# Splitting three of the expert-row gathers into two partition ranges, with staged copies of the trailing indices

A Trainium2 kernel in raw Bass, reviewed for correctness before it was run.

## The reference

~~~python
import math
import jax, jax.numpy as jnp
from jax import lax
import numpy as np
D_MODEL = 1024
BATCH = 1
SEQ = 128
DEPTH = 1
DEC_BATCH = 1
DEC_SEQ = 128
PAST_LEN = 128
GRID_W = 64
EPS = 1e-6
SSM_WIDTH = D_MODEL // 2
SSM_GROUP = 16
SSM_GROUPS = SSM_WIDTH // SSM_GROUP
SSM_STATE = 64
MLA_HEADS = 8
QK_NOPE = 64
QK_ROPE = 32
V_DIM = 64
Q_RANK = 384
KV_RANK = 256
MLA_WIDTH = MLA_HEADS * V_DIM
MIX_WIDTH = SSM_WIDTH + MLA_WIDTH
IN_WIDTH = SSM_WIDTH + Q_RANK + KV_RANK + QK_ROPE
IN_SPLITS = (SSM_WIDTH, SSM_WIDTH + Q_RANK, SSM_WIDTH + Q_RANK + KV_RANK)
ROPE_BASE = 10000.0
Q_BLOCK = 128
N_KEYS = 128
N_EXPERTS = N_KEYS * N_KEYS
PEER_HEADS = 8
PEER_TOPK = 16
KEY_DIM = 128
TOKEN_BLOCK = 128
kernel_name = "hymba_s5_mla_peer_prefix_dit"
F32 = jnp.float32
def rmsnorm(x, g):
    xf = x.astype(F32)
    y = xf * lax.rsqrt(jnp.mean(xf * xf, axis=-1, keepdims=True) + EPS)
    return (y * g.astype(F32)).astype(x.dtype)
def modulation(cvec, w_mod, b_mod):
    m = jax.nn.silu(cvec) @ w_mod + b_mod
    return jnp.split(m[..., None, :], 6, axis=-1)
def modulate(x, g, shift, scale):
    return rmsnorm(x, g) * (1 + scale) + shift
def axial_rope_tables(n_tokens):
    n_rows = n_tokens // GRID_W
    rows = jnp.repeat(jnp.arange(n_rows, dtype=F32), GRID_W)
    cols = jnp.tile(jnp.arange(GRID_W, dtype=F32), n_rows)
    half = QK_ROPE // 2
    inv_freq = 1.0 / (ROPE_BASE ** (jnp.arange(0, half, 2, dtype=F32) / half))
    ang_r = rows[:, None] * inv_freq
    ang_c = cols[:, None] * inv_freq
    ang = jnp.concatenate([ang_r, ang_r, ang_c, ang_c], axis=-1)
    return jnp.cos(ang), jnp.sin(ang)
def apply_rope(x, cos, sin):
    xs = x.reshape(x.shape[:-1] + (2, 2, QK_ROPE // 4))
    rot = jnp.stack([-xs[..., 1, :], xs[..., 0, :]], axis=-2).reshape(x.shape)
    return (x * cos + rot * sin).astype(x.dtype)
def cmul(ar, ai, br, bi):
    return ar * br - ai * bi, ar * bi + ai * br
def s5_discretise(lam_re, lam_im, log_dt):
    dt = jnp.exp(log_dt.astype(F32))[:, None]
    lr, li = lam_re.astype(F32), lam_im.astype(F32)
    mag = jnp.exp(lr * dt)
    ab_re, ab_im = mag * jnp.cos(li * dt), mag * jnp.sin(li * dt)
    den = lr * lr + li * li
    f_re, f_im = cmul(ab_re - 1.0, ab_im, lr / den, -li / den)
    return ab_re, ab_im, f_re, f_im
def s5_combine(e1, e2):
    a1r, a1i, b1r, b1i = e1
    a2r, a2i, b2r, b2i = e2
    ar, ai = cmul(a2r, a2i, a1r, a1i)
    br, bi = cmul(a2r, a2i, b1r, b1i)
    return ar, ai, br + b2r, bi + b2i
def s5_scan(uf, b_re, b_im, lam_re, lam_im, log_dt, h0, reverse):
    ab_re, ab_im, f_re, f_im = s5_discretise(lam_re, lam_im, log_dt)
    bu_re = jnp.einsum('btgp,gnp->btgn', uf, b_re.astype(F32))
    bu_im = jnp.einsum('btgp,gnp->btgn', uf, b_im.astype(F32))
    bu_re, bu_im = cmul(f_re, f_im, bu_re, bu_im)
    if h0 is not None:
        h_re0, h_im0 = cmul(ab_re, ab_im, h0[0].astype(F32), h0[1].astype(F32))
        edge = -1 if reverse else 0
        bu_re = bu_re.at[:, edge].add(h_re0)
        bu_im = bu_im.at[:, edge].add(h_im0)
    a_re = jnp.broadcast_to(ab_re, bu_re.shape)
    a_im = jnp.broadcast_to(ab_im, bu_im.shape)
    _, _, h_re, h_im = lax.associative_scan(s5_combine, (a_re, a_im, bu_re, bu_im),
                                            reverse=reverse, axis=1)
    return h_re, h_im
def s5_mixer(u, p, h0_state):
    B, T, _ = u.shape
    uf = u.astype(F32).reshape(B, T, SSM_GROUPS, SSM_GROUP)
    y = uf * p['ssm_d'].astype(F32).reshape(SSM_GROUPS, SSM_GROUP)
    finals = []
    for d, reverse in ((0, False), (1, True)):
        init = None if h0_state is None else (h0_state[:, d, 0], h0_state[:, d, 1])
        h_re, h_im = s5_scan(uf, p['ssm_b_re'][d], p['ssm_b_im'][d], p['ssm_lam_re'][d],
                             p['ssm_lam_im'][d], p['ssm_log_dt'][d], init, reverse)
        y = y + (jnp.einsum('btgn,gpn->btgp', h_re, p['ssm_c_re'][d].astype(F32))
                 - jnp.einsum('btgn,gpn->btgp', h_im, p['ssm_c_im'][d].astype(F32)))
        edge = 0 if reverse else -1
        finals.append(jnp.stack([h_re[:, edge], h_im[:, edge]], axis=1))
    state = jnp.stack(finals, axis=1)
    yg = jax.nn.gelu(y.reshape(B, T, SSM_WIDTH))
    out = yg * jax.nn.sigmoid(yg @ p['w_glu'].astype(F32))
    return out.astype(u.dtype), state.astype(u.dtype)
def attend(q, k, v):
    B, T, H, dk = q.shape
    dv = v.shape[-1]
    nb = T // Q_BLOCK
    qb = q.reshape(B, nb, Q_BLOCK, H, dk).transpose(1, 0, 2, 3, 4)
    scale = dk ** -0.5
    def one_block(qblk):
        s = jnp.einsum('bqhd,bshd->bhqs', qblk, k).astype(F32) * scale
        w = jax.nn.softmax(s, axis=-1).astype(v.dtype)
        return jnp.einsum('bhqs,bshd->bqhd', w, v)
    o = lax.map(one_block, qb)
    return o.transpose(1, 0, 2, 3, 4).reshape(B, T, H * dv)
def peer(h, w_query, sub_keys, u_table, v_table):
    B, T, D = h.shape
    x = h.reshape(B * T, D)
    q = (x @ w_query).reshape(-1, PEER_HEADS, 2, KEY_DIM)
    s = jnp.einsum('nhid,hikd->nhik', q, sub_keys).astype(F32)
    top_s, top_i = lax.top_k(s, PEER_TOPK)
    cand_s = (top_s[..., 0, :, None] + top_s[..., 1, None, :]).reshape(-1, PEER_HEADS, PEER_TOPK * PEER_TOPK)
    cand_i = (top_i[..., 0, :, None] * N_KEYS + top_i[..., 1, None, :]).reshape(-1, PEER_HEADS, PEER_TOPK * PEER_TOPK)
    best_s, pos = lax.top_k(cand_s, PEER_TOPK)
    idx = jnp.take_along_axis(cand_i, pos, axis=-1)
    g = jax.nn.softmax(best_s, axis=-1)
    nblk = x.shape[0] // TOKEN_BLOCK
    def one_block(args):
        xb, ib, gb = args
        act = jax.nn.gelu(jnp.einsum('nd,nhkd->nhk', xb, u_table[ib]).astype(F32)) * gb
        return jnp.einsum('nhk,nhkd->nd', act.astype(xb.dtype), v_table[ib])
    out = lax.map(one_block, (x.reshape(nblk, TOKEN_BLOCK, D),
                              idx.reshape(nblk, TOKEN_BLOCK, PEER_HEADS, PEER_TOPK),
                              g.reshape(nblk, TOKEN_BLOCK, PEER_HEADS, PEER_TOPK)))
    return out.reshape(B, T, D)
def trunk_layer(x, cvec, p, rope=None, ctx=None):
    B, T, _ = x.shape
    sh1, sc1, g1, sh2, sc2, g2 = modulation(cvec, p['w_mod'], p['b_mod'])
    h = modulate(x, p['norm1'], sh1, sc1)
    u, c_q, c_kv, k_rope = jnp.split(h @ p['w_in'], IN_SPLITS, axis=-1)
    ssm_out, ssm_state = s5_mixer(u, p, None if ctx is None else ctx[2])
    q = (rmsnorm(c_q, p['q_norm']) @ p['w_uq']).reshape(B, T, MLA_HEADS, QK_NOPE + QK_ROPE)
    ckv = rmsnorm(c_kv, p['kv_norm'])
    if ctx is None:
        ckv_all, krope_all = ckv, k_rope
    else:
        cos, sin = rope
        q = jnp.concatenate([q[..., :QK_NOPE],
                             apply_rope(q[..., QK_NOPE:], cos[:, None, :], sin[:, None, :])], axis=-1)
        ckv_all = jnp.concatenate([ctx[0].astype(ckv.dtype), ckv], axis=1)
        krope_all = jnp.concatenate([ctx[1].astype(k_rope.dtype), apply_rope(k_rope, cos, sin)], axis=1)
    S = ckv_all.shape[1]
    k_nope = (ckv_all @ p['w_uk']).reshape(B, S, MLA_HEADS, QK_NOPE)
    v = (ckv_all @ p['w_uv']).reshape(B, S, MLA_HEADS, V_DIM)
    k = jnp.concatenate([k_nope, jnp.broadcast_to(krope_all[:, :, None, :], (B, S, MLA_HEADS, QK_ROPE))], axis=-1)
    attn = attend(q, k, v)
    mix = jnp.concatenate([ssm_out, attn], axis=-1) @ p['w_out']
    x = x + g1 * mix
    h2 = modulate(x, p['norm2'], sh2, sc2)
    x = x + g2 * peer(h2, p['w_query'], p['sub_keys'], p['u_table'], p['v_table'])
    return x, ckv, k_rope, ssm_state
def setup_inputs(seed: int = 0) -> dict:
    key = jax.random.key(seed)
    ks = list(jax.random.split(key, 40))
    cnt = [0]
    def nk():
        cnt[0] += 1
        return ks[cnt[0] - 1]
    def nrm(shape, s):
        return s * jax.random.normal(nk(), shape, F32)
    L, G, N, P, D = DEPTH, SSM_GROUPS, SSM_STATE, SSM_GROUP, D_MODEL
    return {
        'x_prompt': nrm((BATCH, SEQ, D), 1.0),
        'x_sample': nrm((DEC_BATCH, DEC_SEQ, D), 1.0),
        'c': nrm((DEC_BATCH, D), 1.0),
        'cache_ckv': nrm((DEC_BATCH, L, PAST_LEN, KV_RANK), 1.0),
        'cache_krope': nrm((DEC_BATCH, L, PAST_LEN, QK_ROPE), 1.0),
        'state_ssm': nrm((DEC_BATCH, L, 2, 2, G, N), 0.5),
        'c_ctx': nrm((D,), 1.0),
        'w_mod': nrm((L, D, 6 * D), 0.5 * D ** -0.5),
        'b_mod': nrm((L, 6 * D), 0.02),
        'norm1': 1.0 + nrm((L, D), 0.02),
        'w_in': nrm((L, D, IN_WIDTH), D ** -0.5),
        'ssm_lam_re': -0.5 + nrm((L, 2, G, N), 0.01),
        'ssm_lam_im': jnp.pi * jnp.arange(N, dtype=F32) + nrm((L, 2, G, N), 0.01),
        'ssm_log_dt': jax.random.uniform(nk(), (L, 2, G), F32, math.log(1e-3), math.log(1e-1)),
        'ssm_b_re': nrm((L, 2, G, N, P), (2 * P) ** -0.5),
        'ssm_b_im': nrm((L, 2, G, N, P), (2 * P) ** -0.5),
        'ssm_c_re': nrm((L, 2, G, P, N), (2 * N) ** -0.5),
        'ssm_c_im': nrm((L, 2, G, P, N), (2 * N) ** -0.5),
        'ssm_d': nrm((L, SSM_WIDTH), 1.0),
        'w_glu': nrm((L, SSM_WIDTH, SSM_WIDTH), SSM_WIDTH ** -0.5),
        'q_norm': 1.0 + nrm((L, Q_RANK), 0.02),
        'w_uq': nrm((L, Q_RANK, MLA_HEADS * (QK_NOPE + QK_ROPE)), Q_RANK ** -0.5),
        'kv_norm': 1.0 + nrm((L, KV_RANK), 0.02),
        'w_uk': nrm((L, KV_RANK, MLA_HEADS * QK_NOPE), KV_RANK ** -0.5),
        'w_uv': nrm((L, KV_RANK, MLA_HEADS * V_DIM), KV_RANK ** -0.5),
        'w_out': nrm((L, MIX_WIDTH, D), MIX_WIDTH ** -0.5),
        'norm2': 1.0 + nrm((L, D), 0.02),
        'w_query': nrm((L, D, PEER_HEADS * 2 * KEY_DIM), D ** -0.5),
        'sub_keys': nrm((L, PEER_HEADS, 2, N_KEYS, KEY_DIM), KEY_DIM ** -0.5),
        'u_table': nrm((L, N_EXPERTS, D), D ** -0.5),
        'v_table': nrm((L, N_EXPERTS, D), 0.5),
        'final_norm': 1.0 + nrm((D,), 0.02),
    }
def reference(x_prompt, x_sample, c, cache_ckv, cache_krope, state_ssm, c_ctx,
              w_mod, b_mod, norm1, w_in, ssm_lam_re, ssm_lam_im, ssm_log_dt,
              ssm_b_re, ssm_b_im, ssm_c_re, ssm_c_im, ssm_d, w_glu, q_norm, w_uq,
              kv_norm, w_uk, w_uv, w_out, norm2, w_query, sub_keys, u_table, v_table,
              final_norm):
    cos, sin = axial_rope_tables(x_sample.shape[1])
    yp, ys = x_prompt, x_sample
    ckv_list, krope_list, ssm_list = [], [], []
    for l in range(DEPTH):
        p = {
            'w_mod': w_mod[l], 'b_mod': b_mod[l], 'norm1': norm1[l], 'w_in': w_in[l],
            'ssm_lam_re': ssm_lam_re[l], 'ssm_lam_im': ssm_lam_im[l], 'ssm_log_dt': ssm_log_dt[l],
            'ssm_b_re': ssm_b_re[l], 'ssm_b_im': ssm_b_im[l], 'ssm_c_re': ssm_c_re[l],
            'ssm_c_im': ssm_c_im[l], 'ssm_d': ssm_d[l], 'w_glu': w_glu[l],
            'q_norm': q_norm[l], 'w_uq': w_uq[l], 'kv_norm': kv_norm[l], 'w_uk': w_uk[l],
            'w_uv': w_uv[l], 'w_out': w_out[l], 'norm2': norm2[l], 'w_query': w_query[l],
            'sub_keys': sub_keys[l], 'u_table': u_table[l], 'v_table': v_table[l],
        }
        yp, ckv_l, krope_l, ssm_l = trunk_layer(yp, c_ctx, p)
        ckv_list.append(ckv_l)
        krope_list.append(krope_l)
        ssm_list.append(ssm_l)
        ys, _, _, _ = trunk_layer(ys, c, p, rope=(cos, sin),
                                  ctx=(cache_ckv[:, l], cache_krope[:, l], state_ssm[:, l]))
    y_prompt = rmsnorm(yp, final_norm)
    y_sample = rmsnorm(ys, final_norm)
    new_ckv = jnp.stack(ckv_list, axis=1)
    new_krope = jnp.stack(krope_list, axis=1)
    new_ssm = jnp.stack(ssm_list, axis=1)
    return (y_prompt, y_sample, new_ckv, new_krope, new_ssm)
_drawn_inputs = setup_inputs
def setup_inputs(seed=0):
    import zlib
    import numpy as np
    out = dict(_drawn_inputs(seed))
    spreads = {}
    factors = {'cache_ckv': 2.805,
     'cache_krope': 4.693,
     'norm1': 2.883,
     'ssm_lam_re': 4.461,
     'q_norm': 8.0,
     'kv_norm': 3.133,
     'norm2': 4.052,
     'final_norm': 2.902}
    for name, (base, spread) in spreads.items():
        noise = np.random.default_rng([zlib.crc32(name.encode()), seed]).standard_normal(out[name].shape)
        drawn = base * np.exp(spread * noise) if base else spread * noise
        out[name] = __import__('jax').numpy.asarray(drawn.astype(out[name].dtype))
    for name, factor in factors.items():
        out[name] = (out[name] * factor).astype(out[name].dtype)
    return out
~~~

## The kernel before

This version passed the check below.

Parts that the change does not touch are left out, as marked.

~~~python
import math
from contextlib import ExitStack
import numpy as np
import concourse.bass as bass
from concourse import mybir
F32 = mybir.dt.float32
U32 = mybir.dt.uint32
ALU = mybir.AluOpType
ACT = mybir.ActivationFunctionType
AX = mybir.AxisListType
P = 128
G = 2
D = 1024
KD = D // P
EPS = 1e-6
SSM = 512
SG, SN, SP_ = 32, 64, 16
TILES = SG * SN // P
DT = 2 * TILES
NC = SSM // P
STEP = 4
CHUNKS = P // STEP
SL = CHUNKS + 1
POWERS = 10
QR, KVR, ROPE, NOPE, VD = 384, 256, 32, 64, 64
QKV = QR + ROPE + KVR
HEADS = 8
QK = NOPE + ROPE
SCALE = QK ** -0.5
PH, TOPK, NKEYS = 8, 16, 128
HI = PH * 2
PICKS = PH * TOPK
BATCH = 4
NB = PICKS // BATCH
NU = G * NB
DEEP = 12
SLOTS = 16
UNITS = 8
UP = PICKS * G // UNITS
PAGE = 2048
MAGIC = 12582912.0
INV_2PI = 1.0 / (2.0 * math.pi)
C1 = 6.28125
C2 = 2.0 * math.pi - C1
LOW = -3.0e38
TWO_PI = 6.283185
LATE, LATE2, SPARE = 16, 17, 18
RING = 4096
PAGES = [(f"mod0.{k}", (0, 1, 2, 3, 4, 5, 0, 1)[k]) for k in range(8)]
PAGES += [("in_u.0", 2), ("in_u.1", 3), ("qkv.0", 4), ("qkv.1", 5), ("qkv.2", 0), ("mod1.0", 1), ("uq", 6), ("ukv", 7)]
PAGES += [(f"mod1.{k}", 1 + k % 3) for k in range(1, 8)] + [("glu", 3), ("out0.1", 1)]
PAGES += [("mod2a.0", 15), ("out1.1", 14), ("out0.0", 2), ("mod2a.1", 8), ("out1.0", 13), ("mod2a.2", 9), ("mod2a.3", 15), ("query0.0", 8), ("query0.1", 9)]
PAGES += [(f"mod2b.{i}", (15, 3)[i % 2]) for i in range(4)]
PAGES += [("query1.0", LATE2), ("query1.1", LATE), ("query2.0", 1), ("query2.1", 14), ("query3.0", 8), ("query3.1", 9)]
ORDER = {name: n for n, (name, _) in enumerate(PAGES)}
SCORED = [0, 0, 1, 2, 4, 5, 3, 6, 7]
BY_TANH = [28, 29, 30, 31]
LAST = PICKS * G - 1
CUBE, ROOT = 0.044715, math.sqrt(2.0 / math.pi)
FIRST_SEARCH = [15, 16, 17, 18, 20, 21, 22, 24, 25, 27]
SEARCH = {2: (54, 1), 3: (77, 2)} | {u: (32 * u - 30, 2) for u in range(4, 8)}
def row_plan():
    free = [SPARE, 15, 3, 4, 5, 2, 13]
    arriving = {11: 0, 45: 15, 54: 6, 55: 7, 89: 1, 90: 14, 97: 8}
    rows, before, uses, queue = [], [], [], [(p, None) for p in free]
    count = {}
    for pick in range(PICKS * G):
        if pick in arriving:
            queue.insert(0, (arriving[pick], None))
        page_, prior = queue.pop(0)
        rows.append(page_)
        before.append(prior)
        count[page_] = count.get(page_, 0) + 1
        uses.append(count[page_])
        if pick - 2 in ADDED:
            queue.append((rows[pick - 2], pick - 2))
        if pick not in ADDED and (page_ != 15 or pick >= 45):
            queue.append((page_, pick))
    return rows, before, uses
ADDED = [2, 5, 9, 13] + list(range(41, 96, 4))
def summed_rank(pick):
    return pick + 1 - added_rank(pick)
def added_rank(pick):
    return sum(p <= pick for p in ADDED)
def bank_plan():
    order = [("mq0", 5), ("xT_0_0", 6), ("xT_0_1", 7), ("xT_1_0", 0), ("xT_1_1", 1), ("mcol", 4), ("W_0_0", 2), ("W_0_1", 3),
             ("W_1_0", 5), ("W_1_1", 4), ("u_0", 6), ("u_1", 7), ("u_2", 2), ("u_3", 3),
             ("W_2_0", 4), ("W_2_1", 5), ("cq_0", 6), ("kv_0", 7), ("W_3_0", 2), ("W_3_1", 3), ("mq1", 3), ("K", 4)]
    five = [2, 6, 7, 1, 0]
    names = ["cqT_0", "ckvT_0", "q_0_0", "q_0_1", "k0", "v0", "qT_0_0", "qT_0_1", "kT_0_0", "kT_0_1", "s_0_0", "s_0_1"]
    order += [(n, five[i % 5]) for i, n in enumerate(names)]
    order += [("pT_0_0", 7), ("pT_0_1", 1), ("row_g1_0_0", 0), ("row_g1_0_1", 6), ("glu0", 4), ("at0", 2)]
    order += [("mix_0_0", 0), ("mix_0_1", 7), ("mq2a", 3), ("mcs", 1), ("mcc", 2), ("glu1", 6), ("cq_1", 4), ("kv_1", 5),
              ("h2T_0_0", 1), ("h2T_0_1", 2), ("mq2b", 3), ("qry_0_0a", 6), ("sc_0_0a", 7), ("qry_0_0b", 1), ("sc_0_0b", 2),
              ("hlast", 7), ("back_0_0", 6), ("back_0_1", 7), ("mix_1_0", 2), ("mix_1_1", 6)]
    four = [7, 4, 5, 3]
    names = ["cqT_1", "ckvT_1", "q_1_0", "q_1_1", "qry_0_1", "k1", "sc_0_1", "k2", "v1", "v2", "kT_1_0", "kT_1_1", "kT_2_0", "kT_2_1",
# ... lines 98 to 100 left out
             "row_g2_0_0", "row_g2_0_1", "row_g2_1_0", "row_g2_1_1"]
    order += [(n, four[i % 4]) for i, n in enumerate(names)]
    order += [(f"acc_{g}_{h}", 2 * g + h) for g in range(G) for h in range(2)]
    plan, uses = {}, [0] * 8
# ... lines 105 to 108 left out
VEC = {"sh1": 0, "sc1": 1, "g1": 2, "sh2": 3, "sc2": 4, "g2": 5}
CONSTS = [("ccol", KD * G), ("lam", 3 * DT), ("h0", 4 * DT), ("dcol", NC), ("n1col", KD), ("n2col", KD), ("qncol", 3), ("kvcol", 2),
          ("iota", TOPK), ("chunk", SL), ("ident", P), ("phase", P), ("rope", 2 * ROPE)]
def layer(nc, x_prompt, x_sample, consts_in, powers_in, w_mod01, w_mod2, b_mod, w_in_u, w_in_qkv, bmat, cmat,
          w_glu, w_uq, kv_norm, w_ukv, w_out, w_query, keys, uv_table,
          final_norm, cache_ckv, cache_krope,
          y_prompt, y_sample, new_ckv, new_krope, new_ssm):
    plan = bank_plan()
    ROW, ROW_BEFORE, ROW_USE = row_plan()
    with ExitStack() as ctx:
        def sb(name, shape, dt=F32):
            return ctx.enter_context(nc.sbuf_tensor(name, shape, dt))
        def sem(name):
            return ctx.enter_context(nc.semaphore(name))
        WIN0 = 8 * PAGE
        Y0 = WIN0 + 128 + 4096
        Z0 = Y0 + 2 * DT * 6 * SP_
        TAB0 = Z0 + 2 * 4 * 8 * 2 * SL
        U0 = TAB0 + 2 * DT * SL
        MEM = U0 + 1024
        TOK1 = 15 * PAGE
        mem = sb("mem", [P, MEM])
        late = sb("late", [P, 6176])
        yb = sb("yb", [P, 2048])
        spare_page = sb("spare_page", [P, PAGE])
        x = sb("x", [P, G, D])
        h = sb("h", [P, G, D])
        hT = sb("hT", [P, KD, G * P])
        mixT = hT
        modrow = sb("modrow", [P, 3, 512])
        brow = sb("brow", [P, 512])
        scol = sb("scol", [P, KD, 32])
        krope = sb("krope", [P, 3, ROPE])
        cqT1 = sb("cqT1", [P, QR])
        ones0 = sb("ones0", [P, 2 * SL])
        half_neg = sb("half_neg", [P, 4])
        half_pi = sb("half_pi", [P, 1])
        consts = sb("consts", [P, sum(n for _, n in CONSTS)])
        small = sb("small", [P, 821])
        psum = ctx.enter_context(nc.psum_tensor("psum", [P, 8, 512], F32))
        cut, at = {}, 0
        for name, n in CONSTS:
            cut[name] = consts[:, at:at + n]
            at += n
        ccol = cut["ccol"].rearrange("p (k g) -> p k g", k=KD)
        lam_sb, dcol, n1col, n2col, qncol, kvcol = (cut[k] for k in ("lam", "dcol", "n1col", "n2col", "qncol", "kvcol"))
        h0_sb = cut["h0"].rearrange("p (r a g) -> p r a g", r=2, g=G)
        iota, chunk_no, ident = cut["iota"], cut["chunk"], cut["ident"]
        phase = cut["phase"].rearrange("p (t m) -> p t m", t=STEP)
        rope = cut["rope"].rearrange("p (a d) -> p a d", a=2)
        lre, lim, ldt = lam_sb[:, 0:DT], lam_sb[:, DT:2 * DT], lam_sb[:, 2 * DT:3 * DT]
        o = [0]
        def part(n):
            o[0] += n
            return small[:, o[0] - n:o[0]]
        msx, rstd = part(2), part(2)
        ms_a, rstd_a = part(4), part(4)
        ms_2, rstd_2 = part(2), part(2)
        ms_f, rstd_f = part(2), part(2)
        rad4 = part(DT)
        hlast = part(2 * DT)
        pair_sel = part(4)
        acol, bcol = part(G * KD).rearrange("p (g k) -> p g k", g=G), part(G * KD).rearrange("p (g k) -> p g k", g=G)
        mx, nb, rs, rr = part(8), part(8), part(8), part(8)
        dots, gel, wts = part(SLOTS), part(SLOTS), part(SLOTS)
        krt = part(2 * ROPE).rearrange("p (i a d) -> p i a d", i=2, a=1)
        ssum, rsum = part(2), part(2)
        idx = part(PICKS * G).bitcast(U32)
        gate = part(PICKS * G)
        first_idx = part(1).bitcast(U32)
        last_idx = part(2).bitcast(U32)
        inner, half_dot = part(1), part(1)
        o = [12 * PAGE + DEEP * P]
        def part(n):
            o[0] += n
            return mem[:, o[0] - n:o[0]]
        tops = part(64).rearrange("p (i n) -> p i n", i=4)
        topi = part(64).bitcast(U32).rearrange("p (i n) -> p i n", i=4)
        topf = part(64).rearrange("p (i n) -> p i n", i=4)
        best = part(UP).rearrange("p (a n) -> p a n", a=2)
        pos = part(UP).bitcast(U32).rearrange("p (a n) -> p a n", a=2)
        halves = part(2 * UP).bitcast(U32).rearrange("p (a r n) -> p a r n", a=2, r=2)
        halvesf, numbers = (part(2 * UP).rearrange("p (a r n) -> p a r n", a=2, r=2) for _ in range(2))
        def page(n):
            if n == SPARE:
                return spare_page[:, :]
            if n >= LATE:
                return late[:, PAGE * (n - LATE):PAGE * (n - LATE) + PAGE]
            return mem[:, PAGE * n:PAGE * n + PAGE]
        o = [6 * PAGE]
        def early(n):
            o[0] += n
            return mem[:, o[0] - n:o[0]]
        bm = early(2 * DT * SP_).rearrange("p (r a q) -> p r a q", r=2, q=SP_)
        powers, sang, cang, mag = (early(DT * POWERS).rearrange("p (a k) -> p a k", k=POWERS) for _ in range(4))
# ... lines 204 to 207 left out
        WORK = 4 * 8 * 2 * SL
        work = [mem[:, at_:at_ + WORK].rearrange("p (k n) -> p k n", k=4) for at_ in (Z0, Z0 + WORK, WIN0, WIN0 + WORK)]
        spare = spare_page[:, :].rearrange("p (a k q) -> p a k q", a=DT, k=STEP)
        sparer = spare_page[:, :].rearrange("p (a q k) -> p a q k", a=DT, k=STEP)
# ... lines 212 to 268 left out
        root_diag = [diag[:, DEEP - 1, :], cqT1[:, 0:P]]
        def row_of(pick):
            return page(ROW[pick])
        filled = [sem(f"bank{b}_filled") for b in range(8)]
        emptied = [sem(f"bank{b}_emptied") for b in range(8)]
        landed = {p: sem(f"page{p}_landed") for p in (0, 1, 2, 3, 4, 5, 6, 7, 8, 9, 13, 14, 15, LATE, LATE2)}
        uq_tail_in = sem("uq_tail_in")
        mod_used = sem("mod_used")
        consts_here, powers_in_, x_in, b_in, c_in, brow_in, late_in = (
            sem(n) for n in ("consts_here", "powers_here", "x_in", "b_in", "c_in", "brow_in", "late_in"))
        kvb_in, keys_in, fn_in, cache_in = (sem(n) for n in ("kvb_in", "keys_in", "fn_in", "cache_in"))
        act_step, dve_step, pool_step, pool_set = sem("act_step"), sem("dve_step"), sem("pool_step"), sem("pool_set")
        silu_ready, dt_ready, lrp_ready, mag_ready, arg_ready, sine_ready, coef_used = (
            sem(n) for n in ("silu_ready", "dt_ready", "lrp_ready", "mag_ready", "arg_ready", "sine_ready", "coef_used"))
        angle_ready, tab_ready, xpow_ready, x0_ready, lag0_ready, ypow_ready = (
            sem(n) for n in ("angle_ready", "tab_ready", "xpow_ready", "x0_ready", "lag0_ready", "ypow_ready"))
        sqx_ready, rstdx_ready, xn_ready = sem("sqx_ready"), sem("rstdx_ready"), sem("xn_ready")
        cols_ready, forward_done, ones_ready, h0_ready = sem("cols_ready"), sem("forward_done"), sem("ones_ready"), sem("h0_ready")
        x0_zeroed = sem("x0_zeroed")
        sqa_ready, rstda_ready, latent_ready, ckv_ready, krope_ready = (
            sem(n) for n in ("sqa_ready", "rstda_ready", "latent_ready", "ckv_ready", "krope_ready"))
        dec_ready, bu_ready, bu_used, prod_ready, v_ready, g_ready, qd_ready, qp_ready, last_ready = (
            sem(n) for n in ("dec_ready", "bu_ready", "bu_used", "prod_ready", "v_ready", "g_ready",
                             "qd_ready", "qp_ready", "last_ready"))
        sum_ready, out_used, cols2_ready, rootd_ready = (sem(n) for n in ("sum_ready", "out_used", "cols2_ready", "rootd_ready"))
        qkv_used, first_ready = sem("qkv_used"), sem("first_ready")
        ut_in, toep_in = ([sem(f"{n}_in{c}") for c in range(NC)] for n in ("ut", "toep"))
        y_ready, ysb_ready, ysh_ready, y_read, yg_ready, ygh_ready, ssm_ready = (
            sem(n) for n in ("y_ready", "ysb_ready", "ysh_ready", "y_read", "yg_ready", "ygh_ready", "ssm_ready"))
        q_ready, k_ready, nb_ready, exp_ready, rr_ready, probs_ready = (
            sem(n) for n in ("q_ready", "k_ready", "nb_ready", "exp_ready", "rr_ready", "probs_ready"))
        g1_ready, sq2_ready, rstd2_ready, h2_ready, g2_ready = (
            sem(n) for n in ("g1_ready", "sq2_ready", "rstd2_ready", "h2_ready", "g2_ready"))
        scores_ready, best_ready, gexp_ready, idx_ready, gates_ready = (
            sem(n) for n in ("scores_ready", "best_ready", "gexp_ready", "idx_ready", "gates_ready"))
        row_landed = {p: sem(f"row{p}_landed") for p in sorted(set(ROW))}
        dots_ready, gel_ready, wts_ready, diag_ready, row_free, row_added = (
            sem(n) for n in ("dots_ready", "gel_ready", "wts_ready", "diag_ready", "row_free", "row_added"))
        sqf_ready, rstdf_ready, y_out_ready, stored = sem("sqf_ready"), sem("rstdf_ready"), sem("y_out_ready"), sem("stored")
        ckv_stored, ssm_stored = sem("ckv_stored"), sem("ssm_stored")
        low_meant, high_squared = sem("low_meant"), sem("high_squared")
        low_summed, low_squared, low_normed, low_out = sem("low_summed"), sem("low_squared"), sem("low_normed"), sem("low_out")
        last_u_landed, last_idx_ready = sem("last_u_landed"), sem("last_idx_ready")
        ms_low, ms_high = msx[:, 0:1], msx[:, 1:2]
        block = ctx.enter_context(nc.Block())
        def bank(name):
            return psum[:, plan[name][0], :]
        def wait_filled(eng, name):
            b, n = plan[name]
            eng.wait_ge(filled[b], n)
        def wait_emptied(eng, name):
            b, n = plan[name]
            eng.wait_ge(emptied[b], n)
        def empties(ins, name):
            ins.then_inc(emptied[plan[name][0]], 1)
        def page_at(name):
            return PAGES[ORDER[name]][1]
        def weight(name, cols, k):
            return page(page_at(name))[:, 0:k * cols].rearrange("p (k n) -> p k n", k=k)
        def view(u, k):
            return work[u][:, k, :].rearrange("p (a g n) -> p a g n", a=8, g=G)
        def table(u, s, lo, hi):
            return tabs[:, s, 8 * u:8 * u + 8, lo:hi].unsqueeze(2).to_broadcast([P, 8, G, hi - lo])
        def side_of(e):
            return slice(64 * e, 64 * e + 64)
        def chunks(ap, d):
            return ap[:, :, ::-1] if d else ap
        MOD = [f"mod0.{k}" for k in range(8)] + [f"mod1.{k}" for k in range(8)] + [f"mod2{s}.{i}" for s in "ab" for i in range(4)]
        SRC = {f"mod{q}.{k}": w_mod01[q, k] for q in range(2) for k in range(KD)}
        SRC |= {f"mod2{s}.{i}": w_mod2["ab".index(s), i] for s in "ab" for i in range(4)}
        SRC |= {f"in_u.{i}": w_in_u[:, PAGE * i:PAGE * i + PAGE] for i in range(2)}
        SRC |= {f"qkv.{i}": w_in_qkv[:, 3 * QKV * i:min(3 * i + 3, KD) * QKV] for i in range(3)}
# ... lines 341 to 343 left out
        LAST_USE = {"in_u.0": "u_3", "in_u.1": "u_3", "qkv.0": "kv_1", "qkv.1": "kv_1", "qkv.2": "kv_1", "uq": "q_1_1", "ukv": "v2", "glu": "glu1", "out0.1": "mix_1_0", "out1.1": "mix_1_1",
# ... lines 345 to 347 left out
        def _(sp):
            def wait_used(name):
                if name in MOD:
                    sp.wait_ge(mod_used, MOD.index(name) + 1)
                else:
                    wait_filled(sp, LAST_USE[name])
            def load(name):
                n, at_ = ORDER[name], page_at(name)
                prior = [p for p, where in PAGES[:n] if where == at_]
                if prior:
                    wait_used(prior[-1])
                src = SRC[name]
                sp.dma_start(page(at_)[:, 0:src.shape[1]], src).then_inc(landed[at_], 16)
            def inputs_to_chunks(c):
                wait_emptied(sp, f"u_{c}")
                for j in range(4):
                    sp.dma_start(ut[:, c, j, :], us[32 * j:32 * j + 32, :, c, :]).then_inc(ut_in[c], 16)
            def kernel_windows(c):
                wait_emptied(sp, "K")
                for j in range(4):
                    rows = kern[32 * j:32 * j + 32, c, :]
                    windows = bass.AP(rows.tensor, rows.offset, [list(rows.ap[0]), [SP_, STEP], [1, STEP * SP_]])
                    sp.dma_start(toep[:, c, j, :], windows).then_inc(toep_in[c], 16)
            sp.dma_start(consts[:, :], consts_in).then_inc(consts_here, 16)
# ... lines 372 to 405 left out
            sp.wait_ge(y_ready, 2)
            load("out1.1")
            sp.wait_ge(last_ready, 2 * NC)
            load("mod2a.0")
            load("out0.1")
            sp.wait_ge(y_ready, NC)
            load("mod2a.1")
            load("out0.0")
            for n in range(ORDER["mod2a.1"] + 1, ORDER["mod2b.0"]):
                load(PAGES[n][0])
            sp.dma_start(page(10), keys).then_inc(keys_in, 16)
            wait_filled(sp, "at0")
            sp.dma_start(att[1].ckvn[:, 0, :], cache_ckv).then_inc(cache_in, 16)
            load("mod2b.0")
            load("mod2b.1")
            load("query1.0")
            load("mod2b.2")
            sp.wait_ge(sq2_ready, 1)
            load("query1.1")
            load("mod2b.3")
            for n in range(ORDER["query2.0"], len(PAGES)):
                load(PAGES[n][0])
            sp.wait_ge(best_ready, 8)
            sp.dma_start(fnb, final_norm.to_broadcast([P, D])).then_inc(fn_in, 16)
            sp.wait_ge(y_out_ready, 1)
            sp.dma_start(y_prompt, h[:, 0, :]).then_inc(stored, 16)
            sp.wait_ge(low_out, 1)
            sp.wait_ge(y_out_ready, 2)
            sp.dma_start(y_sample, h[:, 1, :]).then_inc(stored, 16)
            sp.wait_ge(stored, 2 * 16)
            sp.wait_ge(ckv_stored, 2 * 16)
            sp.wait_ge(ssm_stored, 16)
        @block.tensor
        def _(pe):
            def start(name):
                b, n = plan[name]
                if n > 1:
                    pe.wait_ge(emptied[b], n - 1)
                return psum[:, b, :]
            def finish(ins, name):
                ins.then_inc(filled[plan[name][0]], 1)
            def arrived(name):
                at_ = page_at(name)
                pe.wait_ge(landed[at_], 16 * sum(where == at_ for _, where in PAGES[:ORDER[name] + 1]))
            def bias(q, js):
                pe.wait_ge(brow_in, 16)
                for j in js:
                    pe.matmul(bank(f"mq{q}")[32 * j:32 * j + 32, :], ident[:, 4 * q + j:4 * q + j + 1].to_broadcast([P, 32]), brow[:, :],
                              start=False, stop=False, tile_position=(0, 32 * j))
            def quad_step(q, k):
# ... lines 456 to 474 left out
            def pair_step(s, i):
                name, j0 = f"mq2{s}", 2 * "ab".index(s)
                out = start(name) if i == 0 else bank(name)
                arrived(f"mod2{s}.{i}")
# ... lines 479 to 481 left out
                for k in range(2):
                    for j in range(2):
                        at_ = 64 * k + 32 * j
                        mm = pe.matmul(out[at_:at_ + 32, :], scol[:, 2 * i + k, :], w[:, 2 * k + j, :],
                                       start=i == 0, stop=i == 3, tile_position=(0, at_))
                if i < 3:
                    mm.then_inc(mod_used, 1)
# ... lines 489 to 504 left out
            def transposes(name, sources, rows=P):
                out = start(name)
                for i, src in enumerate(sources):
                    mm = pe.transpose(out[0:rows, P * i:P * i + P], src, ident)
                finish(mm, name)
            def input_weights(c):
# ... lines 511 to 515 left out
                for d, r, j in by_direction if c < 2 else by_block:
                    at_ = 256 * r + 64 * j
                    for e in range(2):
                        es, hs = side_of(e), side_of(e ^ d)
                        mm = pe.matmul(outs[d][es, at_:at_ + 64], xrow[hs, r, 8 * c + 4 * d + j, :, :].rearrange("p q k -> p (q k)"),
                                       ident[hs, hs], start=True, stop=True, tile_position=(hs.start, es.start))
                    if r == 1 and j == 3:
# ... lines 523 to 530 left out
            def kernels():
# ... lines 532 to 535 left out
                for c in range(NC):
                    for d, at_, lo, hi in ((0, 3, 0, 4), (1, 0, 2, 6)):
                        for r in range(2):
                            for j in range(4):
                                a, o_ = 8 * c + 4 * d + j, 112 * c + SP_ * at_
                                mm = pe.matmul(out[32 * j:32 * j + 32, o_:o_ + SP_ * (hi - lo)], x0[:, a, r, :],
                                               ypow[:, r, a, lo:hi, :].rearrange("p k q -> p (k q)"),
# ... lines 543 to 545 left out
            def s5_in(u):
# ... lines 547 to 551 left out
                for r in range(2):
                    for j in range(4):
                        for d in range(2):
                            at_ = 256 * r + 64 * j
                            for e in range(2):
                                es, hs = side_of(e), side_of(e ^ d)
                                mm = pe.matmul(psum[hs, d, at_:at_ + 64], win[es, u, r, 4 * d + j, :],
                                               chunks(ut[es, u, j, :].rearrange("p (g n) -> p g n", g=G), d),
                                               start=True, stop=True, tile_position=(es.start, hs.start))
# ... lines 561 to 767 left out
            def accumulate(pick):
# ... lines 769 to 773 left out
                if pick == LAST:
                    pe.wait_ge(row_landed[ROW[pick]], 16 * ROW_USE[pick])
                for half in range(1 if pick == LAST else 0, 2):
                    ends = pick == LAST - 1 if g == 1 and half == 0 else last
# ... lines 778 to 959 left out
        def _(act):
# ... lines 961 to 1108 left out
            def first_scored(half):
# ... lines 1110 to 1112 left out
                act.sem_inc(scores_ready, 1)
            def soft_exp(found, lo, n_):
                act.wait_ge(best_ready, found)
                cut_ = gate[:, lo:lo + n_]
                act.activation(cut_, cut_, ACT.Exp).then_inc(gexp_ready, 1)
            def weigh(pick):
# ... lines 1119 to 1128 left out
                else:
                    act.activation(gel[:, cut_], dots[:, cut_], ACT.Gelu_apprx_tanh).then_inc(gel_ready, 1)
                act.wait_ge(gates_ready, pick // BATCH + 1)
                act.wait_ge(gel_ready, pick + 1)
                if pick - SLOTS in ADDED:
# ... lines 1134 to 1247 left out
            for pick in range(PICKS * G):
# ... lines 1249 to 1315 left out
                elif pick in (104, 105, 106, 107):
                    spread_evac("g2", (pick - 104) // 2, pick % 2, g2b[:, (pick - 104) // 2, :], g2_ready)
                for u, (first_, every) in SEARCH.items():
                    if pick == first_ + 9 * every:
                        soft_exp(2 * u + 2, UP * u, UP)
# ... lines 1321 to 1326 left out
        def _(pool):
# ... lines 1328 to 1342 left out
            pool.memset(yb[:, :], 0.0).then_inc(x0_zeroed, 1)
            def inverse_root(out, src, width, sem_, count, signal):
                pool.wait_ge(sem_, count)
                for lo, hi, w in width:
                    step(pool.tensor_scalar(src[:, lo:hi], src[:, lo:hi], 1.0 / w, EPS, ALU.mult, ALU.add))
# ... lines 1348 to 1354 left out
            def s5_turns(u):
                for r, (k, tab) in enumerate(((1, 1), (3, 0))):
                    pool.wait_ge(qd_ready, 2 * u + r + 1)
                    pool.tensor_tensor(view(u, k), view(u, k), table(u, tab, 0, SL), ALU.mult).then_inc(qp_ready, 1)
# ... lines 1359 to 1361 left out
            def s5_last(u):
                pool.wait_ge(sum_ready, 2 * u + 2)
                hl = hlast.rearrange("p (d r c j) -> p d r c j", d=2, r=2, c=NC)
                for r in range(2):
                    pool.tensor_copy(hl[:, :, r, u, :], view(u, r)[:, :, 0, CHUNKS].rearrange("p (d j) -> p d j", d=2)).then_inc(last_ready, 1)
            def available(page_, pick):
                if page_ == SPARE:
                    return
                if page_ == 15:
                    if pick < 45:
                        pool.wait_ge(mod_used, MOD.index("mod2b.2") + 1)
                    else:
                        wait_filled(pool, "at1")
                elif page_ == 3:
                    pool.wait_ge(mod_used, MOD.index("mod2b.3") + 1)
                elif page_ in (4, 5):
                    pool.wait_ge(qkv_used, page_ - 3)
                elif page_ in (2, 13):
                    pool.wait_ge(out_used, 1 + (2, 13).index(page_))
                elif page_ == 0:
                    wait_filled(pool, "q_1_1")
                elif page_ in (6, 7):
                    pool.wait_ge(sq2_ready, 2)
                elif page_ in (1, 14):
                    wait_filled(pool, "qry_1_2")
                else:
                    wait_filled(pool, "qry_1_3")
            def gather(pick):
                if pick == 0:
                    pool.wait_ge(first_ready, 1)
                elif pick == 1 or pick % BATCH == 0:
                    pool.wait_ge(idx_ready, pick // BATCH + 1)
                if ROW_BEFORE[pick] is None:
                    available(ROW[pick], pick)
                elif ROW_BEFORE[pick] in ADDED:
                    pool.wait_ge(row_added, added_rank(ROW_BEFORE[pick]))
                else:
                    pool.wait_ge(row_free, summed_rank(ROW_BEFORE[pick]))
                if pick == LAST:
                    halves_of_rows = uv_table.rearrange("n (s d) -> (n s) d", s=2)
                    pool.wait_ge(last_idx_ready, 2)
                    pool.indirect_dma_start(row_of(pick)[:, 0:D], None, halves_of_rows,
                                            bass.IndirectOffsetOnAxis(ap=last_idx[:, 0:1], axis=0)).then_inc(last_u_landed, 16)
                    pool.indirect_dma_start(row_of(pick)[:, D:2 * D], None, halves_of_rows,
                                            bass.IndirectOffsetOnAxis(ap=last_idx[:, 1:2], axis=0)).then_inc(row_landed[ROW[pick]], 16)
                    return
                pool.indirect_dma_start(row_of(pick), None, uv_table,
                                        bass.IndirectOffsetOnAxis(ap=idx[:, pick:pick + 1] if pick else first_idx, axis=0)).then_inc(row_landed[ROW[pick]], 16)
            s5_sums(0)
            for u in range(NC):
                if u + 1 < NC:
                    s5_sums(u + 1)
                if u == 1:
                    inverse_root(rstd_a[:, 0:2], ms_a[:, 0:2], [(0, 1, QR), (1, 2, KVR)], sqa_ready, 2, rstda_ready)
                if u == 2:
                    pool.wait_ge(latent_ready, 1)
                    pool.wait_ge(kvb_in, 16)
                    pool.tensor_tensor(ckv_out, att[0].ckvn[:, 0, :], kvb, ALU.mult).then_inc(ckv_ready, 1)
                s5_turns(u)
                s5_last(u)
            inverse_root(rstd_2[:, 0:1], ms_2[:, 0:1], [(0, 1, D)], sq2_ready, 1, rstd2_ready)
            for pick in range(PICKS * G):
                gather(pick)
                if pick == 4:
                    inverse_root(rstd_a[:, 2:4], ms_a[:, 2:4], [(0, 1, QR), (1, 2, KVR)], sqa_ready, 4, rstda_ready)
                if pick == 53:
                    inverse_root(rstd_2[:, 1:2], ms_2[:, 1:2], [(0, 1, D)], sq2_ready, 2, rstd2_ready)
                if pick == 4 * (NB + 8):
                    inverse_root(rstd_f[:, 0:1], ms_f[:, 0:1], [(0, 1, D)], sqf_ready, 1, rstdf_ready)
            pool.wait_ge(low_squared, 1)
            pool.tensor_scalar(ms_low, ms_low, 1.0 / D, EPS, ALU.mult, ALU.add).then_inc(low_meant, 1)
# ... lines 1433 to 1435 left out
        def _(dve):
# ... lines 1437 to 1451 left out
            step(dve.tensor_scalar(kturn, turns, INV_2PI, MAGIC, ALU.mult, ALU.add))
            step(dve.tensor_scalar(kturn, kturn, MAGIC, None, ALU.subtract))
            step(dve.scalar_tensor_tensor(turns, kturn, -C1, turns, ALU.mult, ALU.add))
            step(dve.scalar_tensor_tensor(turns, kturn, -C2, turns, ALU.mult, ALU.add))
            step(dve.tensor_scalar(turns, turns, INV_2PI, None, ALU.mult))
            def wrap(s, c, ready):
                step(dve.tensor_scalar(c, s, MAGIC, MAGIC, ALU.add, ALU.subtract))
# ... lines 1459 to 1469 left out
            tt(sang, sang, mag, ALU.mult)
            step(dve.tensor_scalar(am1, cang[:, :, 8], -1.0, None, ALU.add))
            tt(t0, am1, lre, ALU.mult)
            tt(t1, sang[:, :, 8], lim, ALU.mult)
# ... lines 1474 to 1573 left out
            def softmax_max(g, q):
# ... lines 1575 to 1577 left out
                step(dve.tensor_reduce(mx[:, some], bank(f"s_{g}_{q}").rearrange("p (a n) -> p a n", a=a.per), AX.X, ALU.max))
                dve.tensor_scalar(nb[:, some], mx[:, some], -SCALE, None, ALU.mult).then_inc(nb_ready, 1)
            def softmax_sum(g):
                dve.wait_ge(exp_ready, g + 1)
# ... lines 1582 to 1634 left out
            def tables_first(u, heads):
                dve.wait_ge(scores_ready, heads[1] if u == 0 else SCORED.index(u) + 1)
                tables = slice(2 * heads[0], 2 * heads[1])
                keys_ = [s_sb[u][:, NKEYS * r:NKEYS * r + NKEYS] for r in range(2 * heads[0], 2 * heads[1])]
# ... lines 1639 to 1652 left out
            def pairs_second(u, heads):
# ... lines 1654 to 1657 left out
                ins.then_inc(best_ready, 1)
            def search(u, at_):
                heads, part_ = (at_ // 5, at_ // 5 + 1), at_ % 5
                if part_ == 0:
# ... lines 1662 to 1708 left out
            def last_row_halves():
                dve.wait_ge(idx_ready, NU)
                for i in range(2):
                    dve.tensor_scalar(last_idx[:, i:i + 1], idx[:, LAST:LAST + 1], 2.0, float(i), ALU.mult, ALU.add).then_inc(last_idx_ready, 1)
            def product(pick):
                slot, row = pick % SLOTS, row_of(pick)
# ... lines 1715 to 1718 left out
                else:
                    dve.wait_ge(row_landed[ROW[pick]], 16 * ROW_USE[pick])
                dve.tensor_tensor_reduce(out=row[:, 0:D], in0=row[:, 0:D], in1=h[:, pick // PICKS, :],
                                         scale=1.0, scalar=0.0, op0=ALU.mult, op1=ALU.add,
# ... lines 1723 to 1747 left out
            def finish_prompt():
                dve.wait_ge(rstdf_ready, 1)
                dve.wait_ge(fn_in, 16)
                dve.scalar_tensor_tensor(h[:, 0, :], x[:, 0, :], rstd_f[:, 0:1], fnb, ALU.mult, ALU.mult).then_inc(y_out_ready, 1)
            def sample_half(half):
                name, cut_ = f"acc_1_{half}", slice(512 * half, 512 * half + 512)
# ... lines 1754 to 1758 left out
            def finish_sample():
                low = row_of(LAST)[:, D:D + 512]
                dve.wait_ge(g2_ready, 4)
                dve.wait_ge(row_landed[ROW[LAST]], 16 * ROW_USE[LAST])
                tt(low, low, g2b[:, 1, 0:512], ALU.mult)
                dve.wait_ge(wts_ready, LAST + 1)
# ... lines 1765 to 1777 left out
                dve.wait_ge(rstdf_ready, 2)
                dve.scalar_tensor_tensor(h[:, 1, 512:D], high, rstd_f[:, 1:2], fnb[:, 512:D], ALU.mult, ALU.mult).then_inc(y_out_ready, 1)
            s5_products(0)
            tt(spare, mat(cm, 0), lag_im, ALU.mult)
# ... lines 1782 to 1882 left out
def lag_powers():
# ... lines 1884 to 1887 left out
    return np.tile(out.reshape(1, DT * POWERS), (P, 1))
# ... lines 1889 to 1899 left out
def kernel(**inputs):
# ... lines 1901 to 1906 left out
    columns = {
# ... lines 1908 to 1913 left out
        "iota": np.tile(np.arange(TOPK, dtype=np.float32), (P, 1)), "ident": np.eye(P, dtype=np.float32),
        "chunk": np.tile(np.arange(SL, dtype=np.float32) * STEP, (P, 1)), "phase": by_phase(),
# ... lines 1916 to 1938 left out
    aps = {k: nc.dram_tensor(k, v.shape, F32, kind="ExternalInput").ap() for k, v in arrays.items()}
    aps |= {k: nc.dram_tensor(k, s, F32, kind="ExternalOutput").ap() for k, s in outs.items()}
# ... lines 1941 to 1945 left out
~~~

## The change

For three picks listed in `SPLIT`, the gather of 128 expert rows becomes two indirect DMAs: the last `n_` partitions first, then the rest. The second range's indices start at partition 0 already. The trailing ones are copied by the sync queue into `end_idx`, so that they start at partition 0 too. `row_plan` counts two landings for such a pick, so the existing waits on `row_landed` cover both transfers. The store of `y_prompt` stays on the sync queue, ahead of the last index copy.

~~~diff
--- before.py
+++ after.py
@@ -56,8 +56,9 @@
 SCORED = [0, 0, 1, 2, 4, 5, 3, 6, 7]
 BY_TANH = [28, 29, 30, 31]
 LAST = PICKS * G - 1
 CUBE, ROOT = 0.044715, math.sqrt(2.0 / math.pi)
+SPLIT = {182: 2, 214: 24, 230: 8}
 FIRST_SEARCH = [15, 16, 17, 18, 20, 21, 22, 24, 25, 27]
 SEARCH = {2: (54, 1), 3: (77, 2)} | {u: (32 * u - 30, 2) for u in range(4, 8)}
 def row_plan():
     free = [SPARE, 15, 3, 4, 5, 2, 13]
@@ -69,9 +70,9 @@
             queue.insert(0, (arriving[pick], None))
         page_, prior = queue.pop(0)
         rows.append(page_)
         before.append(prior)
-        count[page_] = count.get(page_, 0) + 1
+        count[page_] = count.get(page_, 0) + 1 + (pick in SPLIT)
         uses.append(count[page_])
         if pick - 2 in ADDED:
             queue.append((rows[pick - 2], pick - 2))
         if pick not in ADDED and (page_ != 15 or pick >= 45):
@@ -143,9 +144,9 @@
         ones0 = sb("ones0", [P, 2 * SL])
         half_neg = sb("half_neg", [P, 4])
         half_pi = sb("half_pi", [P, 1])
         consts = sb("consts", [P, sum(n for _, n in CONSTS)])
-        small = sb("small", [P, 821])
+        small = sb("small", [P, 825])
         psum = ctx.enter_context(nc.psum_tensor("psum", [P, 8, 512], F32))
         cut, at = {}, 0
         for name, n in CONSTS:
             cut[name] = consts[:, at:at + n]
@@ -175,8 +176,9 @@
         ssum, rsum = part(2), part(2)
         idx = part(PICKS * G).bitcast(U32)
         gate = part(PICKS * G)
         first_idx = part(1).bitcast(U32)
+        end_idx = part(4).bitcast(U32)
         last_idx = part(2).bitcast(U32)
         inner, half_dot = part(1), part(1)
         o = [12 * PAGE + DEEP * P]
         def part(n):
@@ -305,8 +307,9 @@
         dots_ready, gel_ready, wts_ready, diag_ready, row_free, row_added = (
             sem(n) for n in ("dots_ready", "gel_ready", "wts_ready", "diag_ready", "row_free", "row_added"))
         sqf_ready, rstdf_ready, y_out_ready, stored = sem("sqf_ready"), sem("rstdf_ready"), sem("y_out_ready"), sem("stored")
         ckv_stored, ssm_stored = sem("ckv_stored"), sem("ssm_stored")
+        end_idx_in = {pick: sem(f"end_idx{pick}_in") for pick in SPLIT}
         low_meant, high_squared = sem("low_meant"), sem("high_squared")
         low_summed, low_squared, low_normed, low_out = sem("low_summed"), sem("low_squared"), sem("low_normed"), sem("low_out")
         last_u_landed, last_idx_ready = sem("last_u_landed"), sem("last_idx_ready")
         ms_low, ms_high = msx[:, 0:1], msx[:, 1:2]
@@ -426,10 +429,14 @@
             for n in range(ORDER["query2.0"], len(PAGES)):
                 load(PAGES[n][0])
             sp.wait_ge(best_ready, 8)
             sp.dma_start(fnb, final_norm.to_broadcast([P, D])).then_inc(fn_in, 16)
-            sp.wait_ge(y_out_ready, 1)
-            sp.dma_start(y_prompt, h[:, 0, :]).then_inc(stored, 16)
+            for at_, (pick, n_) in enumerate(SPLIT.items()):
+                if pick == 230:
+                    sp.wait_ge(y_out_ready, 1)
+                    sp.dma_start(y_prompt, h[:, 0, :]).then_inc(stored, 16)
+                sp.wait_ge(idx_ready, pick // BATCH + 1)
+                sp.dma_start(end_idx[0:n_, at_:at_ + 1], idx[P - n_:P, pick:pick + 1]).then_inc(end_idx_in[pick], 16)
             sp.wait_ge(low_out, 1)
             sp.wait_ge(y_out_ready, 2)
             sp.dma_start(y_sample, h[:, 1, :]).then_inc(stored, 16)
             sp.wait_ge(stored, 2 * 16)
@@ -1404,8 +1411,16 @@
                                             bass.IndirectOffsetOnAxis(ap=last_idx[:, 0:1], axis=0)).then_inc(last_u_landed, 16)
                     pool.indirect_dma_start(row_of(pick)[:, D:2 * D], None, halves_of_rows,
                                             bass.IndirectOffsetOnAxis(ap=last_idx[:, 1:2], axis=0)).then_inc(row_landed[ROW[pick]], 16)
                     return
+                if pick in SPLIT:
+                    at_, n_ = list(SPLIT).index(pick), SPLIT[pick]
+                    pool.wait_ge(end_idx_in[pick], 16)
+                    pool.indirect_dma_start(row_of(pick)[P - n_:P, :], None, uv_table,
+                                            bass.IndirectOffsetOnAxis(ap=end_idx[0:n_, at_:at_ + 1], axis=0)).then_inc(row_landed[ROW[pick]], 16)
+                    pool.indirect_dma_start(row_of(pick)[0:P - n_, :], None, uv_table,
+                                            bass.IndirectOffsetOnAxis(ap=idx[0:P - n_, pick:pick + 1], axis=0)).then_inc(row_landed[ROW[pick]], 16)
+                    return
                 pool.indirect_dma_start(row_of(pick), None, uv_table,
                                         bass.IndirectOffsetOnAxis(ap=idx[:, pick:pick + 1] if pick else first_idx, axis=0)).then_inc(row_landed[ROW[pick]], 16)
             s5_sums(0)
             for u in range(NC):
~~~

## The check

The check is the build for the chip, then a run in the instruction-level simulator with its race detector on. The run must end, and the outputs must be finite and agree with the reference within bounds. The ways it can end:

A. it passes
B. a data race: two accesses to the same memory (SBUF, PSUM or DRAM) that nothing orders, a PSUM bank conflict among them
C. a semaphore race: a wait that different increments can meet, or an increment or clear that is not ordered with a wait and can change what the wait sees
D. deadlock or hang: instructions wait on each other for ever, whether the build finds the cycle, the simulator stops, or the run times out
E. NaN or inf turns up in an output or on the way
F. wrong values: finite, but they differ from the reference by more than the check allows
G. a read of memory that was never written or still holds another tile's data, or an access out of bounds
H. the build refuses the kernel: no space, an operand or instruction that the hardware rules do not allow, or a check of the builder such as low-precision accumulation
I. the chip stops the program with an error

## The review, before the run

**Landing counts (riskiest bookkeeping).** Each half of a split gather adds 16 to `row_landed[ROW[pick]]`. `count[page_] = count.get(page_, 0) + 1 + (pick in SPLIT)` makes `uses` advance by 2. With k landings before it on that page, the consumer waits for `16 * (k + 2)`, which is every increment issued so far.
- No visible wait names the intermediate `16 * (k + 1)`. Page "DMA: Bandwidth & Descriptors" of the Trainium skill warns about partial counts when two DMAs share a semaphore. Only the full sum is waited on here, so neither half can stand in for the other.
- Later picks on the page inherit the larger count. `product`, `accumulate` for `LAST` and `finish_sample` all read `ROW_USE`.
- `LAST` is 255, is not in `SPLIT`, and keeps its own path.

**Page reuse.** The `ROW_BEFORE` wait stands before the split branch, so both halves follow the release of the old row. None of 182, 214, 230 is in `ADDED`, whose last entry is 93, so `summed_rank` is unchanged. The destinations `[P - n_:P]` and `[0:P - n_]` are disjoint and cover all 128 partitions.

**Indices.** DVE writes `idx`; SP waits `idx_ready` for `pick // BATCH + 1`, which is 46, 54 and 58. These are the thresholds Pool itself uses at picks 180, 212 and 228, so the second half's direct read of `idx` is ordered as well. No shown code rewrites those columns.
- `end_idx` has one column and one semaphore per split pick. Pool waits 16 before reading exactly the `n_` partitions written, so nothing unwritten is read.
- Row mapping: `end_idx[i]` holds `idx[P - n_ + i]` and feeds destination partition `P - n_ + i`. This is correct for 2, 24 and 8.

**Deadlock.** Pool now depends on SP, which issues in order.
- Pick 182 needs `best_ready` 8 and unit 5's indices. `SEARCH` starts that unit at pick 130 and steps by 2, so it ends near 148.
- Pick 214 needs unit 6, searched at about 162 to 180.
- Pick 230 needs unit 7, searched at about 194 to 212, and also `y_out_ready` 1. That comes from `finish_prompt`, which needs `rstdf_ready`, raised by Pool after gather 160.
- All of these need only rows gathered earlier, provided DVE calls `finish_prompt` before it consumes row 230. The call site is not shown, but the Pool step at 160 makes a place shortly after it very likely.
- `fn_in` is started before any new SP wait, so it cannot be held up by them.

**Stores.** Two increments of `stored` remain and the final wait is still 32. The data of `y_prompt` is still guarded by `y_out_ready`.

**Space.** The `part` calls into `small` add up to 817 words before and 821 after, inside 825. The named SBUF tensors total about 219.4 KB per partition, only 16 bytes more than before (a little more with padding). The earlier version fitted with its own scratch setting. Three extra semaphores bring the kernel's total to about 156, well under 256.

**Shapes and operands.** Index and destination partition counts match in both halves. Every index operand starts at partition 0, and both sides of the staging copy are U32. The DMA destination starts at partition 126, 104 or 120, and the destination of such an indirect DMA may start at any partition. No arithmetic changes, so numerics are unaffected.

**Least trusted place.** The SP wait on `y_out_ready` before the staging copy for 230 deserves the least trust, because it puts an output dependency upstream of a gather. Second is the builder's acceptance of an indirect DMA with 2 rows and an odd starting partition.

Chances: A 88%, B 2%, C 2%, D 3%, E 0.5%, F 1.5%, G 1%, H 1.5%, I 0.5%.

Forecast: A

## The result

The version passed the check. It also gave the right result on a Trainium2 chip.

## Which parts matter

Each of these was run through the same check:

- the change without its part at lines 430 to 1408 (from `sp.wait_ge(y_out_ready, 1)`) of the kernel before: deadlocked ("DeadlockException: Deadlock detected! / simulate(): machine quiescent with 46 timeline(s) still parked — deadlock: /   core 0 I-191: parked on SemWait { wait: SyncWait { sync_type: semaphore, id: 253, ant_name: Some("low_out"), wait_mode: sem_ge_imm, wait_value: Some(1), wait_reg: None }, receive_overhead_ns: 0 }")

## Why

The counting change and the two-DMA gather belong together. The run with a part left out tried one direction of that, the larger count without the second landing, and it deadlocked. That run dropped the sync-queue copies and the split branch but kept `count[page_] = count.get(page_, 0) + 1 + (pick in SPLIT)`. Pick 182 then added 16 to its row semaphore, while its `ROW_USE` had grown by 2.

**How that run stops (inferred from the code).**
- On DVE, `product(182)` waits at `dve.wait_ge(row_landed[ROW[pick]], 16 * ROW_USE[pick])`, and 16 are missing.
- After pick 97 the plan cycles through 13 pages, so the next gather on that page is 195. In Pool's order it stands after gather 182, and it waits first at `pool.wait_ge(row_free, summed_rank(ROW_BEFORE[pick]))`, with the value 183 - 18 = 165.
- That release follows the use of row 182, so no later landing can fill the gap.
- On the sync queue, `sp.wait_ge(low_out, 1)` stands after the store of `y_prompt`. The message shows a wait for that value parked. It depends on the tail of the sample, which nobody reaches.

**Landing counts in the full version.** Both halves add 16, and consumers wait for the full sum. The release wait keeps the next gather on the page from being issued earlier, so no foreign increment can meet that sum. By the 13-page cycle, picks 182, 214 and 230 lie on three different pages, and `LAST` on a fourth. Dropping `(pick in SPLIT)` would have let a consumer pass before all 128 rows had landed (not run).

**Staged indices.** SP waits for `idx_ready` 46, 54 and 58, the same thresholds that Pool uses at picks 180, 212 and 228. Each copy has its own column and semaphore, and Pool waits for `pool.wait_ge(end_idx_in[pick], 16)`. Since `end_idx` row i comes from `idx[P - n_ + i]` and feeds partition `P - n_ + i`, the mapping is right. Sharing one semaphore among the copies would have made a partial count ambiguous (not run).

**The new edge to `y_out_ready`.** Gather 230 now waits for SP, which first waits for `y_out_ready` 1. The run with the part left out helps here. If the parked wait is SP's, the only one printed, then SP had passed `sp.wait_ge(y_out_ready, 1)`. DVE executes in order and cannot have passed `product(182)`, so `finish_prompt` must stand before it. The `rstdf_ready` it needs comes from Pool after gather 160. On that reading the new edge points at earlier work, and the full version ended.

**What is not settled.** One parked wait of 46 is printed, so the stop at `product(182)` is deduced. Counting the `sem(...)` calls, `low_out` is the 154th of 156, and its id is 253. If ids follow creation order, the last one is 255, so the kernel would be at the top of the 256. Whether one more would be refused was not run. No run shows whether the indices had to start at partition 0, nor whether the copies alone matter, since they were removed together with the split gathers.

## On a chip

The simulator pass leaves open in which order the DMA engines of the two halves finish; "DMA: Bandwidth & Descriptors" in the Trainium skill says that they finish independently and that only the full count means the data has landed, and the code waits for the full sum. The reported chip run gave the right result, which covers the values for that run. Nothing shown says whether the split makes the kernel faster.

## The review in hindsight

The forecast was right, and the landing count decided it: "With k landings before it on that page, the consumer waits for `16 * (k + 2)`, which is every increment issued so far." The deadlock of the run with a part left out fits that link from the other side, though its stop at `product(182)` is deduced.

The place named as least trusted, SP's wait for `y_out_ready` ahead of the copy for 230, rested on "very likely", because the call of `finish_prompt` lies in lines left out. That was a fair hedge; the parked wait for `low_out`, if it is SP's, later let the order be deduced.

There is one flaw of substance. "Three extra semaphores bring the kernel's total to about 156, well under 256" compares the kernel's own count with all the hardware semaphores, and assumes that numbering starts at 0 and nothing else is taken. The tool message gives `low_out` the id 253. If ids go in creation order, the first is 100 and the last 255, so the margin is gone. The count of 156 was right; the limit was not checked. The code shown does not print the first id, so the review could only have marked the margin as unknown.

## What to carry to other kernels

When one transfer is split into several that signal the same semaphore, change the expected count and the number of increments together: the run that kept the larger count with a single gather deadlocked. Wait for the full sum, and check that no later transfer on that semaphore can be issued before the wait is met. When a queue gains a wait ahead of work that others need, place the producer of that wait in its engine's order and confirm that it needs only earlier work.
